# A change to a kernel

A Trainium2 kernel in raw Bass. Each change is traced through the code before it is run; then its result is given, and at the end why.

## The inputs

From the reference program:

~~~python
D_MODEL = 1024
BATCH = 1
SEQ = 512
DEPTH = 2
MEM_LEN = 256
Q_BLOCK = 128
NSA_Q_BLOCK = 32
N_BUCKETS = 32
MAX_DISTANCE = 128
RMS_EPS = 1e-6
ROPE_THETA = 10000.0
NEG_INF = -1e30
D_FF = 2816
A_HEADS = 8
A_KV = 2
A_GRP = A_HEADS // A_KV
A_DH = 64
CMP_LEN = 32
CMP_STRIDE = 16
SLC_LEN = 64
SLC_TOP = 16
WIN = 512
FORCE_BONUS = 1e3
B_HEADS = 8
B_DH = 64
IDX_HEADS = 8
IDX_DH = 32
IDX_TOPK_MAX = 256
C_HEADS = 8
C_Q_RANK = 256
C_KV_RANK = 128
C_DN = 64
C_DR = 32
C_DV = 64
D_HEADS = 4
D_DH = 64
D_DV = 128
X_HEADS = 4
X_DH = 128
N_BIAS_HEADS = A_HEADS + B_HEADS + D_HEADS
EV_SIZES = (A_HEADS * A_DH, 6 * A_KV * A_DH, 3 * A_HEADS,
            B_HEADS * B_DH, B_DH, B_DH, IDX_HEADS * IDX_DH, IDX_DH, IDX_HEADS)
EV_IN = sum(EV_SIZES)
EV_OUT = A_HEADS * A_DH + B_HEADS * B_DH
OD_SIZES = (C_Q_RANK, C_KV_RANK, C_DR, D_HEADS * 2 * D_DH, D_HEADS * 2 * D_DH, D_HEADS * D_DV)
OD_IN = sum(OD_SIZES)
OD_OUT = C_HEADS * C_DV + D_HEADS * D_DV
~~~

The reference program's inputs, by name, type and shape:

~~~text
x: float32 [1, 512, 1024]
mem: float32 [1, 256, 1024]
rel_bias_table: float32 [32, 20]
norm_pre: float32 [2, 4, 1024]
norm_post: float32 [2, 4, 1024]
mem_norm: float32 [2, 1024]
ffn_wg: float32 [2, 2, 1024, 2816]
ffn_wu: float32 [2, 2, 1024, 2816]
ffn_wd: float32 [2, 2, 2816, 1024]
ev_w_in: float32 [1, 1024, 2240]
ev_cmp_pe: float32 [1, 2, 32, 64]
ev_cmp_w: float32 [1, 2, 32, 64, 64]
ev_w_out: float32 [1, 1024, 1024]
od_w_in: float32 [1, 1024, 1952]
od_q_norm: float32 [1, 256]
od_kv_norm: float32 [1, 128]
od_w_uq: float32 [1, 256, 768]
od_w_ukv: float32 [1, 128, 1024]
od_lambda: float32 [1, 4, 64]
od_subln: float32 [1, 128]
od_w_out: float32 [1, 1024, 1024]
xa_wq: float32 [2, 1024, 512]
xa_wkv: float32 [2, 1024, 1024]
xa_wo: float32 [2, 512, 1024]
~~~

## The kernel

This version passes the check below. Parts that the changes do not touch are left out, as marked.

~~~python
import math
import numpy as np
import concourse.bass as bass
from concourse import mybir
F32, F32R, BF16, I32 = mybir.dt.float32, mybir.dt.float32r, mybir.dt.bfloat16, mybir.dt.int32
ACT, ALU, AXIS = mybir.ActivationFunctionType, mybir.AluOpType, mybir.AxisListType
P = 128
D, T, MEM, DFF, DEPTH = 1024, 512, 256, 2816, 2
KC = D // P
NT = T // P
MT = MEM // P
FC = DFF // P
BUCKETS, MAX_DIST = 32, 128
A_HEADS, B_HEADS, C_HEADS, D_HEADS, X_HEADS = 8, 8, 8, 4, 4
BIAS_HEADS = A_HEADS + B_HEADS + D_HEADS
DH, IDX_HEADS, IDX_DH, TOPK = 64, 8, 32, 128
# ... lines 17 to 19 left out
DN, DR, DV = 64, 32, 128
# ... lines 21 to 24 left out
LINE = T + P - 1
# ... lines 26 to 29 left out
HALF = (slice(0, T // 2), slice(T // 2, T))
# ... lines 31 to 35 left out
TAIL_POOL, TAIL_DVE = (1, 3, 5), (0, 2, 4, 6, 7)
N_LOGIT, N_PROB, N_PROBT = 3, 5, 3
IDX_RING = 4
# ... lines 39 to 46 stand in the diff
LAST_RSQRT = {(6, 0): 2, (6, 1): 2, (6, 2): 2, (7, 0): 4}
DOWN_TILES = (8, 7, 7)
EV_IN, OD_IN = 19, 16
IQ, IK, VG, KB, QB, KCMP, VCMP, KS, VS, KW, VW, QA = 0, 2, 3, 4, 5, 9, 10, 11, 12, 13, 14, 15
# ... lines 51 to 93 left out
def build(nc, a):
    UNIT, CHUNK, N_UNITS = plan()
# ... lines 96 to 98 left out
    class Region:
        def __init__(self, at):
            self.at = at
        def put(self, name, shape, dt):
            size = int(np.prod(shape[1:])) * (2 if dt == BF16 else 4)
            t = nc.alloc_sbuf_tensor_at(name, shape, dt, offset=self.at)
            self.at += -(-size // LINE_BYTES) * LINE_BYTES
            assert self.at <= nc.sbuf_usable_end, (name, self.at)
            return t
# ... lines 108 to 134 left out
    at_var = keep.at
# ... lines 136 to 138 left out
    gate = [m.put(f"gate{j}", [P, T], F32) for j in range(2)]
# ... lines 140 to 145 left out
    ev = m.put("ev_proj", [P, EV_IN, T], F32)
# ... lines 147 to 152 left out
    at = m.at
    ev_sets = m.put("ev_sets", [P, N_SETS, SET], F32)
    m.at = at + 9 * 4 * T
    vc_odd = m.put("v_cmp_odd", [P, P], F32)
    cmp_stat = m.put("cmp_stat", [P, 3, NT, 2], F32)
    m.at = at + 10 * 4 * T
    cmp_probT = m.put("cmp_probT", [P, NT * P // 2], F32)
    m.at = at + 11 * 4 * T
    n = Region(at)
    cmp_w = n.put("cmp_w", [P, 2, CMP_LEN // 2, DH], F32)
    cmp_x = n.put("cmp_x", [P, 2, CMP_LEN // 2, 2, N_CMP], F32)
    vcT = n.put("v_cmpT", [DH, 2, N_CMP], F32)
# ... lines 165 to 169 left out
    at = m.at
    n = Region(at + 6144)
# ... lines 172 to 180 stand in the diff
    dv = m.put("diff_v", [P, D_HEADS, NT, P], F32)
    od_bufs = attention_buffers(m, "od")
# ... lines 183 to 186 left out
    at = m.at
    od_strip = [m.put(f"od_strip{j}", [P, T], F32) for j in range(3)]
    n = Region(at)
# ... lines 190 to 192 left out
    at = m.at
    diff_o = m.put("diff_o", [P, D_HEADS, T], F32)
    diff_sq = m.put("diff_sq", [P, D_HEADS, T], F32)
    od_y = Region(at).put("od_y", [P, KC, T], F32)
    mla_sets = Region(at_od + (OD_IN + D_HEADS) * 4 * T).put("mla_sets", [P, N_SETS, SET], F32)
    n = Region(at_od)
# ... lines 199 to 201 left out
    m = Region(at_var)
# ... lines 203 to 219 left out
    lines_dram = nc.dram_tensor("bias_lines", [BIAS_HEADS, LINE + 1], F32, kind="Internal").ap()
    line_rows = nc.dram_tensor("bias_line_rows", [BIAS_HEADS, P, LINE + 1], F32, kind="Internal").ap()
    bank = [nc.alloc_psum_tensor(f"bank{b}", [P, 512], F32) for b in range(8)]
    B_STAT, B_RT = 4, 5
    B_T, B_O = (6, 7), (3, 4)
# ... lines 225 to 230 left out
    def bank_of(name, c, half=0):
        kind = name.rstrip("0123")
        if kind in ("up", "ev_in", "od_in") and c == R:
# ... lines 234 to 241 left out
        half, c = divmod(i, KC)
# ... lines 243 to 249 left out
    B_S = [(0, 1, 2, 5), (0, 1, 2, 5), (2, 5), (0, 1, 2), (0, 1, 2, 5)]
    sems = {}
    def sem(name):
        sems.setdefault(name, nc.alloc_semaphore(name))
        return sems[name]
# ... lines 255 to 259 left out
    chunk_out = sem("chunk_out")
# ... lines 261 to 283 left out
    krope_in = sem("krope_in")
    k_hi_done = sem("k_hi_done")
# ... lines 286 to 291 stand in the diff
    exp_done = sem("exp_done")
    probT_done = sem("probT_done")
# ... lines 294 to 297 left out
    idx_done = sem("idx_done")
    relu_done = sem("relu_done")
# ... lines 300 to 306 stand in the diff
    job_scaled = sem("job_scaled")
    bank_turned = sem("bank_turned")
    bank_copied = [sem(f"bank_copied{b}") for b in range(3)]
# ... lines 310 to 344 left out
    for kind, k in [("pre", 0), ("post", 1), ("pre", 1), ("mem", 0), ("post", 2), ("pre", 2), ("post", 3), ("pre", 3),
                    ("post", 4), ("pre", 4), ("post", 5), ("pre", 5), ("cq", 0), ("ckv", 0), ("sub", 0), ("mem", 1),
                    ("post", 6), ("pre", 6), ("post", 7), ("pre", 7), ("post", 8)]:
# ... lines 348 to 357 left out
    for kind, k in [("post", 1), ("mem", 0), ("post", 2), ("post", 3), ("post", 4), ("post", 5), ("mem", 1), ("post", 6),
                    ("post", 7), ("post", 8)]:
# ... lines 360 to 379 left out
    STRIPS = {0: (ev_heads, ev_strip, [sem(f"ev_strip_in{j}") for j in range(4)], 2),
              2: (list(range(A_HEADS + B_HEADS, BIAS_HEADS)), od_strip, [sem(f"od_strip_in{j}") for j in range(3)], 1)}
    EV_POS = {h: k for k, h in enumerate(ev_heads)}
    def kind_of(job):
        phase, (kind, h, i) = job
# ... lines 385 to 388 left out
        s.update(sums=None, opens=True, closes=True, turns=True)
        if kind.startswith("diff"):
            e = int(kind[-1])
            s.update(q=od[64 * e:64 * e + DH, DQ + h, q], k=od[64 * e:64 * e + DH, DK + h, 0:w], strip=h,
                     v=[dv[:, h, j, :] for j in range(i + 1)], parts=[(0, w, od_strip[h % 3][:, off:off + w], None)],
                     out=(h, slice(0, P), q), turns=e > 0, sums=diff_sum[:, 0, NT * h + i:NT * h + i + 1])
        else:
            s.update(q=xq[:, h, q], k=xkv[:, h, :], scale=-P ** -0.5, w=MEM, blocks=MT,
                     v=[xv[:, h, j, :] for j in range(MT)], parts=[(0, MEM, zero[:, 0:1].to_broadcast([P, MEM]), None)],
                     out=(h, slice(0, P), q), strip=None)
# ... lines 399 to 403 left out
    BUFS = [None, x_bufs, od_bufs, None, x_bufs]
    INFO = [[kind_of((p, job)) for job in jobs] for p, jobs in enumerate(JOBS)]
    n_turns = 0
    for infos in INFO:
        for n, info in enumerate(infos):
            info["turn"] = n_turns
            n_turns += info["turns"]
            after = infos[n + 1]["out"][0] if n + 1 < len(infos) else None
# ... lines 412 to 427 stand in the diff
            job.update(q=mla_q[0:DN + DR, h, tok], k=mla_k[0:DN + DR, h, 0:w],
                       v=[mla_v[:, j, DN * h:DN * h + DN] for j in range(i + 1)])
        job["bias"] = od_causal[:, off:off + w] if kind == "mla" else ev_strip[k % 4][:, off:off + w]
        return job
    GROUPS = {}
    n_bank = n_drain = n_exp = n_coef = n_scaled = n_turn_bank = n_out = n_cmp = 0
    n_copied = [0, 0, 0]
    for phase, names in attention_groups().items():
        GROUPS[phase] = []
        drained, n_quad = [0, 0, 0], 0
        for n, (kind, f, short) in enumerate(names):
            g = dict(kind=kind, f=f, short=short, opens=n == 0 or names[n - 1][1] != f,
                     ends=n + 1 == len(names) or names[n + 1][1] != f)
            g.update(bank0=n_bank, drain0=n_drain, exp0=n_exp, coef0=n_coef, scaled0=n_scaled, turn0=n_turn_bank,
                     out0=n_out, copied0=tuple(n_copied), drained=tuple(drained))
            if kind == "cmp":
                g.update(banks=[[]], n=n_cmp, strip=2 * f + 1)
                n_cmp, n_bank, n_drain, n_exp, n_turn_bank, n_out = (n_cmp + 1, n_bank + 1, n_drain + 1, n_exp + 1,
                                                                     n_turn_bank + 1, n_out + 1)
# ... lines 447 to 458 stand in the diff
                    n_copied[b] += 1
                g.update(set=(ev_sets if phase == 0 else mla_sets)[:, n_quad % N_SETS, :],
# ... lines 461 to 469 stand in the diff
    quad_stat = [t[:].rearrange("p j k -> p (j k)") for t in (neg_max, row_sum, coef)]
    cmp_max, cmp_sum, cmp_coef = (cmp_stat[:, k, :, :] for k in range(3))
    fill_of, fill_end, n_fill = [], {}, 8 * OD_FIRST
    for at_step, count in enumerate(OD_FILL):
        fill_of.append([divmod(n, KC) for n in range(n_fill, n_fill + count)])
# ... lines 475 to 484 left out
    def strip_group(phase, s, size):
        return max(info["strip"] // size for info in INFO[phase][:s + 1])
# ... lines 487 to 506 stand in the diff
            def load(j, src, cols):
                sp.dma_start(raw[j][:, 0:cols], src).then_inc(raw_loaded[j], 16)
# ... lines 509 to 565 left out
        def _(pool):
# ... lines 567 to 569 left out
            def split(j, cols, u, loaded, free):
# ... lines 571 to 576 left out
                pool.tensor_tensor(w_lo[j][:, 0:cols], raw[j][:, 0:cols], w_hi[j][:, 0:cols].bitcast(F32),
                                   ALU.subtract).then_inc(split_done, 1)
# ... lines 579 to 620 left out
            def projection(name, n, s):
# ... lines 622 to 625 left out
                elif s:
# ... lines 627 to 635 left out
            def q_parts(k0, k1):
                if k0 == 0:
# ... lines 638 to 656 stand in the diff
                    pool.wait_ge(chunk_out, CHUNK["ev_in"] + VCMP + 1)
                    pool.wait_ge(aux_in, AUX["ev"])
                kv, g, odd = n // 4, n // 2 % 2, n % 2
                e = slice(DH * g, DH * g + DH)
                proj = ev[e, (KCMP, VCMP)[kv], :]
                blocks = bass.AP(proj.tensor, proj.offset + odd,
                                 [list(proj.ap[0]), [2, CMP_LEN // 2], [CMP_STRIDE, N_CMP]])
# ... lines 664 to 681 stand in the diff
                    pool.wait_ge(group_coef, g["coef0"] + 1)
                    rate = gates[:, :, 3 * g["f"]:3 * g["f"] + 13:12]
# ... lines 684 to 687 left out
            def cmp_shift(s):
                g = GROUPS[0][s]
                pool.wait_ge(job_drained, g["drain0"] + 1)
                pool.tensor_tensor(cmp_prob[:], cmp_logit[:], cmp_max.unsqueeze(3).to_broadcast([P, NT, 2, GC]),
                                   ALU.subtract).then_inc(cmp_shifted, 1)
            def quad_attention(phase, hooks):
                groups = GROUPS[phase]
                for s in range(len(groups) + 1):
                    if s:
                        scale(phase, s - 1)
                    if s < len(groups) and groups[s]["kind"] == "cmp":
                        cmp_shift(s)
                        pool.wait_ge(cmp_shifted, groups[s]["n"] + 1)
                    if s in hooks:
                        if s and groups[s - 1]["kind"] == "cmp":
                            pool.wait_ge(cmp_scaled, groups[s - 1]["n"] + 1)
                        pool.wait_ge(job_drained, groups[s]["drain0"] + 1)
                        hooks[s]()
            def even_projection():
                for k in range(R):
                    straight(UNIT["ev_in"] + k)
                pre_norm_halves(1)
                for k in range(R, EV_IN):
                    straight(UNIT["ev_in"] + k)
                    if k >= EV_IN - 4:
                        pool.wait_ge(split_done, UNIT["ev_in"] + k + 1)
                        cmp_tokens(2 * (k - EV_IN + 4))
# ... lines 715 to 724 stand in the diff
            units(UNIT["ev_out"], KC, 2)
            for n in range(2):
                if n == 1:
# ... lines 728 to 734 left out
                    for k in range(4):
                        rows = slice(DR * k, DR * k + DR)
                        pool.tensor_tensor(mla_q[DN:DN + DR, k, :], rope_x[0][rows, :], rope_x[1][rows, :],
# ... lines 738 to 755 left out
        def _(pe):
# ... lines 757 to 949 left out
            def attention(phase, hooks={}):
# ... lines 951 to 953 left out
                def logit(s):
                    j, info = j0 + s, infos[s]
                    banks = B_S[phase]
                    if s >= len(banks):
                        pe.wait_ge(logit_done, j - len(banks) + 1)
                    if phase == 2 and s == 1:
                        pe.wait_ge(mla_ready, 3)
                    if phase in (1, 4) and (s < len(banks) or s % NT == 0):
                        name = f"xq{0 if phase == 1 else 1}"
                        last = max(s // NT, (banks[s] - CHUNK[name]) % R if s < 3 else 0)
                        pe.wait_ge(chunk_out, CHUNK[name] + last + 1)
# ... lines 965 to 982 left out
                def output(s):
# ... lines 984 to 987 left out
                    chunk, features, tokens = info["out"]
                    pe.wait_ge(probT_copied, t + 1)
                    if chunk >= 2 and tokens.start == 0:
                        if phase == 2:
                            pe.wait_ge(sub_sq, chunk - 1)
                        else:
                            pe.wait_ge(lo_done, SPLIT[OUT_KEY[phase]] + chunk - 1)
# ... lines 995 to 1008 left out
            def quad_attention(phase, hooks={}):
                groups = GROUPS[phase]
                def logits(s):
                    g = groups[s]
                    if g["kind"] == "cmp":
                        if s == 0:
                            pe.wait_ge(rows_done, V_ROWS["ev_v"] + 2 + 2)
                            pe.wait_ge(chunk_out, CHUNK["ev_in"] + EV_IN - 2)
                        else:
                            pe.wait_ge(job_drained, g["drained"][0])
                        for i in range(NT):
# ... lines 1020 to 1037 stand in the diff
                            pe.wait_ge(chunk_out, CHUNK["ukv"] + k + 1)
                        if phase == 3 and s == 1 and b == 0:
                            pe.wait_ge(q_nope, 4 + 4 + R)
                            pe.wait_ge(chunk_out, CHUNK["ukv"] + R)
# ... lines 1042 to 1062 stand in the diff
                        pe.wait_ge(rows_done, V_ROWS["ev_v"] + 2 + 7)
                    for b, jobs in enumerate(g["banks"]):
                        if g["copied0"][b]:
                            pe.wait_ge(bank_copied[b], g["copied0"][b])
                        out = bank[QB_TURN[b]]
                        if g["kind"] == "cmp":
# ... lines 1069 to 1072 left out
                        for job in jobs:
                            pe.wait_ge(job_scaled, g["scaled0"] + g["jobs"].index(job) + 1)
                            for k in range(job["i"] + 1):
                                to, frm = job["bank_cols"].start + P * k, job["cols"].start + P * k
                                mm = pe.transpose(out[:, to:to + P], g["set"][:, frm:frm + P], ident[:])
                        mm.then_inc(bank_turned, 1)
                def output(s):
                    g = groups[s]
# ... lines 1081 to 1085 left out
                    if g["kind"] == "cmp":
                        pe.wait_ge(bank_copied[0], g["copied0"][0] + 1)
                        for i in range(NT):
                            mm = pe.matmul(to[:, P * i:P * i + P], (vc, vc_odd)[i % 2][:],
                                           cmp_probT[:, P * (i // 2):P * (i // 2) + P], start=i == 0, stop=False,
                                           skip_group_check=True)
                        mm.then_inc(group_out, 1)
# ... lines 1093 to 1103 stand in the diff
                                frm = job["cols"].start + P * k
                                mm = pe.matmul(to[job["rows"], job["tok"]], job["v"][k], g["probT"][:, frm:frm + P],
                                               start=g["opens"] and at == 0 and k == 0,
                                               stop=g["ends"] and k == last, skip_group_check=True)
                                if at and k == last:
                                    mm.then_inc(group_out, 1)
                n = len(groups)
# ... lines 1111 to 1119 left out
            def out_projection(name, s, mem, heads, order):
# ... lines 1121 to 1124 left out
                for k, tile in enumerate(order):
# ... lines 1126 to 1150 left out
            def even_mixer(s):
# ... lines 1152 to 1162 left out
                def index_logits(n):
# ... lines 1164 to 1166 left out
                    for j in range(4):
                        e = slice(IDX_DH * j, IDX_DH * j + IDX_DH)
                        pe.matmul(bank[4 + j][:, 0:P * (i + 1)], ev[e, IQ + first // 4, P * i:P * i + P],
                                  ev[e, IK, 0:P * (i + 1)], start=True, stop=True).then_inc(idx_done, 1)
# ... lines 1171 to 1181 left out
                for k, src in enumerate((VS, VW)):
                    pe.wait_ge(chunk_out, c0 + src + 1)
                    turn_rows("ev_v", k, ev[:, src, :], NT)
                pe.wait_ge(aux_in, AUX["ev"])
                for kv in range(2):
                    pe.wait_ge(cmp_x_done, 4 * kv + 4)
# ... lines 1188 to 1233 left out
            def odd_mixer(s):
# ... lines 1235 to 1274 left out
                def value_rows(i):
                    tok = slice(P * i, P * i + P)
# ... lines 1277 to 1329 left out
        def _(act):
# ... lines 1331 to 1376 left out
            def first_half(s, name, y, c):
                src = bank[bank_of(name, c)][:, HALF[0]]
# ... lines 1379 to 1381 left out
            def last_square(s, name, c):
                src = bank[bank_of(name, c, 1)][:, HALF[1]]
# ... lines 1384 to 1399 left out
            def squares(s, name, y, n0=0, n1=KC):
                key = ("post", s)
                last_unit = UNIT[name] + LAST_UNITS[name.rstrip("0123")]
                for c in range(n0, n1):
                    src = y[:, c, :]
                    if c == KC - 1:
                        act.wait_ge(unit_done, last_unit)
                        src = bank[(CHUNK[name] + c) % R][:]
# ... lines 1408 to 1439 left out
            def copy_rows(key, k, dst, tiles, frm=None):
                n = TURN[key] + k
                act.wait_ge(turned, n + 1)
                src = bank[B_T[n % 2] if frm is None else frm][:, 0:P * tiles].rearrange("p (i t) -> p i t", i=tiles)
                act.activation(dst, src, ACT.Copy).then_inc(rows_done, 1)
            def load_strip(phase, k):
                heads, bufs, strip_in, _ = STRIPS[phase]
                src = bass.AP(line_rows.tensor, P * (LINE + 1) * heads[k] + P - 1, [[LINE, P], [1, T]])
# ... lines 1448 to 1451 left out
            def attention(phase, hooks={}, early={}):
                infos, j0 = INFO[phase], JOB0[phase]
                logits, _, probTs = BUFS[phase]
                if phase in STRIPS:
                    heads, bufs, _, size = STRIPS[phase]
# ... lines 1457 to 1483 left out
                def output_leaves(s):
                    f = infos[s]["out"][0]
                    act.wait_ge(pv_done, infos[s]["turn"] + 1)
                    src = bank[B_O[f % 2]]
# ... lines 1488 to 1490 left out
                    else:
                        act.activation(h_hi[:, f, :], src[:], ACT.Copy).then_inc(hi_done, 1)
# ... lines 1493 to 1503 left out
            def quad_attention(phase, hooks={}):
                groups = GROUPS[phase]
                def exp(s, n):
                    g = groups[s]
                    act.wait_ge(job_drained, g["drain0"] + n + 1)
# ... lines 1509 to 1515 left out
                def copy(s, b):
# ... lines 1517 to 1522 left out
                    else:
                        jobs = g["banks"][b]
                        to, w = g["probT"][:, jobs[0]["cols"].start:jobs[-1]["cols"].stop], jobs[-1]["bank_cols"].stop
                    act.activation(to, bank[QB_TURN[b]][:, 0:w], ACT.Copy).then_inc(bank_copied[b], 1)
# ... lines 1527 to 1531 left out
                def high(s):
                    g = groups[s]
                    act.wait_ge(group_out, g["out0"] + 2)
                    act.activation(h_hi[:, g["f"], :], bank[B_O[g["f"] % 2]][:], ACT.Copy).then_inc(hi_done, 1)
# ... lines 1536 to 1560 left out
            def memory(n, split_key):
# ... lines 1562 to 1564 left out
                for c in range(KC):
                    g = G_MEM + KC * n + c
                    act.activation(mem_hi[:, c, :], mem_sb[:, c, :], ACT.Copy, scale=gains[:, g:g + 1]).then_inc(hi_done, 1)
# ... lines 1568 to 1571 left out
            def memory_r(n):
                act.wait_ge(r_turned, SQ["mem", n]["rt"] + 1)
                act.activation(r_mem[:], bank[B_RT][:, 0:MEM], ACT.Copy).then_inc(r_copied, 1)
            def even_mixer(s):
# ... lines 1576 to 1583 left out
                act.activation(gates[:], ev_v[:, 2, :, DH:DH + 3 * A_HEADS], ACT.Exp, scale=-1.0).then_inc(gate_exp, 1)
                for k in range((NT - 1) * IDX_HEADS):
                    i = 1 + k // IDX_HEADS
                    act.wait_ge(idx_done, k + 1)
                    if k >= IDX_RING:
                        act.wait_ge(idx_added, k - IDX_RING + 1)
                    act.activation(relu[k % IDX_RING][:, 0:P * (i + 1)], bank[4 + k % 4][:, 0:P * (i + 1)],
# ... lines 1591 to 1607 stand in the diff
                act.wait_ge(cmp_done, 1)
                for g in range(2):
                    act.activation(kc[DH * g:DH * g + DH, GC * g:GC * g + N_CMP], bank[4][0:DH, N_CMP * g:N_CMP * g + N_CMP],
                                   ACT.Copy).then_inc(rows_done, 1)
                act.wait_ge(cmp_done, 2)
                act.activation(vcT[:], bank[5][0:DH, 0:2 * N_CMP], ACT.Copy).then_inc(rows_done, 1)
                act.wait_ge(cmp_done, 3)
                for g in range(2):
                    cols = slice(DH * g, DH * g + DH)
                    for at, to in ((GC * g, vc), (DH + GC * g, vc_odd)):
                        act.activation(to[at:at + N_CMP, cols], bank[4][0:N_CMP, P + DH * g:P + DH * g + DH],
                                       ACT.Copy).then_inc(rows_done, 1)
# ... lines 1620 to 1629 left out
            def odd_mixer(s):
# ... lines 1631 to 1639 left out
                for k in range(2):
                    act.wait_ge(mla_ready, k + 1)
                    act.activation(cq_hi[:, k, :], od[:, CQ + k, :], ACT.Copy).then_inc(hi_done, 1)
                copy_rows("dv", 0, dv[:, 0, :, :], NT)
                act.wait_ge(mla_ready, 3)
                act.activation(ckv_hi[:], od[:, CKV, :], ACT.Copy).then_inc(hi_done, 1)
# ... lines 1646 to 1654 left out
                for i in range(1, NT):
                    act.wait_ge(v_made, i)
                    act.activation(mla_v[:, i, :], bank[4 + i][:], ACT.Copy).then_inc(q_nope, 1)
                for k in range(4):
                    up_ready(act, 1, k)
                    src = bank[(b0 + k) % R]
                    act.activation(mla_q[0:DN, 2 * k + 1, :], src[DN:P, :], ACT.Copy).then_inc(chunk_out, 1)
                    act.activation(mla_q[0:DN, 2 * k, :], src[0:DN, :], ACT.Copy).then_inc(q_nope, 1)
                act.wait_ge(v_made, NT)
                act.activation(mla_v[:, 0, :], bank[4][:], ACT.Copy).then_inc(q_nope, 1)
                for k in range(4):
                    up_ready(act, 2, k)
                    act.activation(mla_k[0:DN, 2 * k, :], bank[(b0 + k) % R][0:DN, :], ACT.Copy).then_inc(q_nope, 1)
                def sub_high(h):
                    act.wait_ge(sub_normed, h + 1)
                    act.activation(h_hi[:, 4 + h, :], diff_o[:, h, :], ACT.Copy).then_inc(sub_hi, 1)
# ... lines 1671 to 1685 left out
            act.activation(lines[:, 0:512], bank[6][0:BIAS_HEADS, :], ACT.Copy).then_inc(rows_done, 1)
            act.activation(lines[:, 512:LINE + 1], bank[7][0:BIAS_HEADS, 0:LINE + 1 - 512], ACT.Copy).then_inc(rows_done, 1)
# ... lines 1688 to 1693 left out
            act.activation(ident_bf[:], ident[:], ACT.Copy).then_inc(lam_exp, 1)
            act.wait_ge(lines_out, 16)
            rows = bass.AP(lines_dram.tensor, 0, [[LINE + 1, BIAS_HEADS], [0, P], [1, LINE + 1]])
            act.dma_start(line_rows, rows).then_inc(lines_out, 16)
# ... lines 1698 to 1706 left out
        def _(dve):
# ... lines 1708 to 1832 left out
            def leave_pair(name, p):
                dve.wait_ge(unit_done, UNIT[name] + 2 * p + 2)
                src = bank[(CHUNK[name] + p) % R][:].rearrange("p (k t) -> p k t", k=2)
# ... lines 1836 to 1860 left out
            def ffn(s, f):
                u0, c0 = UNIT[f"up{f}"], CHUNK[f"up{f}"]
                def pair(i, first, p, gate_bank):
                    k, n = 4 * first + 2 * p, 2 * first + p
                    dve.wait_ge(unit_done, 4 * i + u0 + k + 1)
                    dve.tensor_tensor(gate[p][:], bank[gate_bank][:], r_sb[:], ALU.mult).then_inc(chunk_out, 1)
# ... lines 1867 to 1870 left out
                    dve.tensor_tensor(up[p][:], gate[p][:], up[p][:], ALU.mult).then_inc(prod_done, 1)
# ... lines 1872 to 1874 left out
                    dve.tensor_tensor(act_lo[:, 2 * i + n, :], up[p][:], act_hi[:, 2 * i + n, :].bitcast(F32),
                                      ALU.subtract).then_inc(act_done, 1)
# ... lines 1877 to 1884 left out
            def memory(n):
                key = ("mem", n)
                for c in range(KC):
                    g = G_MEM + KC * n + c
                    dve.wait_ge(hi_done, SPLIT[f"mem{n}"] + c + 1)
                    dve.scalar_tensor_tensor(mem_lo[:, c, :], mem_sb[:, c, :], gains[:, g:g + 1],
                                             mem_hi[:, c, :].bitcast(F32), ALU.mult, ALU.subtract).then_inc(lo_done, 1)
# ... lines 1892 to 1896 left out
            def attention(phase, hooks={}):
                infos, j0 = INFO[phase], JOB0[phase]
                logits = BUFS[phase][0]
                banks = B_S[phase]
                n, strips_seen = len(infos), [0]
                def logit(s):
                    j, info = j0 + s, infos[s]
                    if phase in STRIPS:
                        _, bufs, strip_in, _ = STRIPS[phase]
# ... lines 1906 to 1917 left out
                def invert(s):
# ... lines 1919 to 1922 left out
                    dve.reciprocal(coef[:, j % 8, 0:k],
                                   row_sum[:, j % 8, 0:k]).then_inc(coef_done, 1 if infos[s]["sums"] is None else 2)
# ... lines 1925 to 1939 left out
                def low(s):
                    f = infos[s]["out"][0]
                    dve.wait_ge(hi_done, SPLIT[OUT_KEY[phase]] + f + 1)
                    dve.tensor_tensor(h_lo[:, f, :], bank[B_O[f % 2]][:], h_hi[:, f, :].bitcast(F32),
                                      ALU.subtract).then_inc(lo_done, 1)
# ... lines 1945 to 1954 left out
            def quad_attention(phase, hooks={}):
                groups, strips_seen = GROUPS[phase], [0]
                def strips_in(last):
                    for k in range(strips_seen[0], last + 1):
                        dve.wait_ge(STRIPS[0][2][k % 4], 16 * (k // 4 + 1))
                        strips_seen[0] = k + 1
                def drain(s, b):
# ... lines 1962 to 1968 stand in the diff
                        dve.tensor_tensor_reduce(
                            out=g["set"][:, job["cols"]], in0=bank[QB_LOGIT[b]][:, job["bank_cols"]], in1=job["bias"],
                            scale=Q_SCALE[phase], scalar=3e38, op0=ALU.add, op1=ALU.min,
                            accum_out=quad_stat[0][:, slot:slot + 1]).then_inc(job_drained, 1)
# ... lines 1973 to 1979 stand in the diff
                            at = 2 * GC * i + GC * e
                            ins = dve.tensor_tensor_reduce(
                                out=cmp_logit[:, i, e, 0:n], in0=bank[QB_LOGIT[0]][:, at:at + n],
                                in1=ev_strip[(2 * g["f"] + e) % 4][:, off:off + CMP_STRIDE * (n - 1) + 1:CMP_STRIDE],
                                scale=Q_SCALE[0], scalar=3e38, op0=ALU.add, op1=ALU.min, accum_out=cmp_max[:, i, e:e + 1])
                    ins.then_inc(job_drained, 1)
                def invert(s):
                    g = groups[s]
                    if g["kind"] == "cmp":
# ... lines 1989 to 1993 left out
                    slots = slice(g["slot"], g["slot"] + 4)
                    dve.reciprocal(quad_stat[2][:, slots], quad_stat[1][:, slots]).then_inc(group_coef, 1)
                def scale(s):
                    g = groups[s]
                    if g["kind"] == "cmp":
# ... lines 1999 to 2005 left out
                            ins = dve.tensor_scalar(out, out, r, job["gate"], ALU.mult, ALU.mult)
                        ins.then_inc(job_scaled, 1)
                def low(s):
                    f = groups[s]["f"]
                    dve.wait_ge(hi_done, SPLIT[OUT_KEY[phase]] + f + 1)
                    dve.tensor_tensor(h_lo[:, f, :], bank[B_O[f % 2]][:], h_hi[:, f, :].bitcast(F32),
                                      ALU.subtract).then_inc(lo_done, 1)
# ... lines 2013 to 2030 left out
            def even_mixer(s):
# ... lines 2032 to 2047 left out
                dve.wait_ge(aux_in, AUX["ev"])
# ... lines 2049 to 2096 left out
            def odd_mixer(s):
# ... lines 2098 to 2102 left out
                for key, d, cs, g0, lo in ((("cq", 0), 2 * P, (CQ, CQ + 1), G_Q, (cq_lo[:, 0, :], cq_lo[:, 1, :])),
# ... lines 2104 to 2110 left out
                    for k, c in enumerate(cs):
                        hi = cq_hi[:, k, :] if key[0] == "cq" else ckv_hi[:]
# ... lines 2113 to 2129 left out
                for k in range(4):
                    rows = slice(DR * k, DR * k + DR)
# ... lines 2132 to 2195 left out
    half = DR // 2
# ... lines 2197 to 2214 left out
def kernel(x, mem, rel_bias_table, norm_pre, norm_post, mem_norm, ffn_wg, ffn_wu, ffn_wd,
# ... lines 2216 to 2232 left out
    sizes = (A_HEADS * DH, 12 * DH, 3 * A_HEADS, B_HEADS * DH, DH, DH, IDX_HEADS * IDX_DH, IDX_DH, IDX_HEADS)
    at = np.cumsum((0,) + sizes)
    qa, kva, ga, qb, kb, vb, iq, ik, iw = (w[:, at[n]:at[n + 1]] for n in range(9))
    pair = [qa[:, DH * h:DH * h + DH] for c in range(4) for h in (c, c + 4)]
# ... lines 2237 to 2239 left out
    rows = [w[DH * h:DH * h + DH] for c in range(4) for h in (c, c + 4)] + [w[A_HEADS * DH:]]
# ... lines 2241 to 2269 left out
~~~

## The check

Each version is built for the chip and then run in the instruction-level simulator with its race detector on. The run must end, and the outputs must be finite and agree with the reference within bounds. A version can fail by a data race, a semaphore race, a deadlock, NaN or inf, wrong values, a read of memory that it has not written, or a refusal by the build. The simulator fills memory that was never written with NaN and refuses most reads of bytes that still belong to an earlier tile.

## Change 1, to the kernel above

~~~diff
--- before.py
+++ after.py
@@ -39,8 +39,10 @@
 SCALE_AT, TURN_AT, OUT_AT = 3, 4, 6
 Q_TURN, Q_OUT, Q_LEAVE = 2, 3, 4
 QB_LOGIT, QB_TURN = (0, 1, 2), (5, 6, 7)
-N_SETS, SET, Q_RING = 3, 2 * (NT + 1) * P, 8
-EV_Q = {1: 2, 2: 3, 3: 4, 4: 5, 6: 6, 7: 7, 8: 8, 9: 9, 11: 10, 12: 11, 17: 12, 18: 13, 20: 14, 21: 15}
+N_SETS, SET, Q_RING = 3, 2 * (NT + 1) * P, 4
+TILED = (((0, 0), (3, 0), (3, 1), (3, 2), (1, 0), (0, 1), (1, 1), (0, 2), (1, 2), (2, 0), (2, 1), (2, 2)),
+         ((0, 0), (3, 0), (3, 1), (0, 1), (3, 2), (1, 0), (0, 2), (1, 1), (2, 0), (2, 1), (1, 2), (2, 2)))
+EV_Q = {2: 1, 6: 2, 8: 3, 11: 4, 12: 5, 17: 6, 20: 7}
 EV_W = {13: (0, 0), 14: (0, 1), 16: (0, 2), 19: (1, 0), 22: (1, 1), 23: (1, 2)}
 OD_W = {1: (0, 0), 2: (0, 1), 3: (0, 2), 4: (1, 0), 5: (1, 1), 6: (1, 2)}
 SECOND_RSQRT = {(4, 1): 1, (4, 2): 1, (5, 0): 1, (5, 1): 1, (5, 2): 2, (6, 0): 1, (6, 1): 1, (6, 2): 2}
@@ -172,9 +174,11 @@
     relu = [n.put(f"relu{j}", [P, T], F32) for j in range(IDX_RING)]
     score = [ev[:, VG, :], sq[0][:], sq_sum[:]]
     ev_y = Region(at).put("ev_y", [P, KC, T], F32)
-    k_st = [[Region(at + 4096 * n + 2048 * p).put(f"k_st{n}_{p}", [P, T], F32R) for p in range(2)] for n in range(4)]
-    k_st.append([Region(at_var + 2048 * c).put(f"k_st4_{c}", [P, T], F32R) for c in (KCMP, VCMP)])
-    q_st = [Region(at_var + 2048 * j).put(f"q_st{j}", [P, T], F32R) for j in (0, 1, 2, 3, KS, VS, KW, VW)]
+    k_parts = [[Region(at + 4096 * n + 2048 * p).put(f"k_{n}_{p}", [P, T], F32R) for p in range(2)] for n in range(2)]
+    k_parts.append([Region(at_var + 2048 * c).put(f"k_2_{p}", [P, T], F32R) for p, c in enumerate((KCMP, VCMP))])
+    q_slots = (0, 1), (2, 3), (KS, VS), (KW, VW)
+    q_parts_of = [[Region(at_var + 2048 * c).put(f"q_{j}_{p}", [P, T], F32R) for p, c in enumerate(q_slots[j])]
+                  for j in range(Q_RING)]
     m = Region(at_var)
     at_od = m.at
     od = m.put("od_proj", [P, OD_IN, T], F32)
@@ -286,6 +290,7 @@
     k_lo_pool = sem("k_lo_pool")
     q_hi_done = sem("q_hi_done")
     q_lo_done = sem("q_lo_done")
+    short_done = sem("short_done")
     cmp_x_done = sem("cmp_x_done")
     qk_done = sem("qk_done")
     logit_done = sem("logit_done")
@@ -300,7 +305,7 @@
     idx_added = sem("idx_added")
     cmp_zero = sem("cmp_zero")
     cmp_done = sem("cmp_done")
-    bank_logits = sem("bank_logits")
+    bank_logits = [sem(f"bank_logits{b}") for b in range(3)]
     job_drained = sem("job_drained")
     job_exp = sem("job_exp")
     group_coef = sem("group_coef")
@@ -412,16 +417,17 @@
             info["ends"] = after != info["out"][0]
     def quad_job(kind, f, e, i):
         w, off, tok = P * (i + 1), T - P - P * i, slice(P * i, P * i + P)
-        job = dict(i=i, w=w, tok=tok, rows=slice(DH * e, DH * e + DH), mask=None, k_lo=None, strip=None, gate=None)
+        job = dict(i=i, w=w, tok=tok, rows=slice(DH * e, DH * e + DH), mask=None, strip=None, gate=None)
         if kind in ("slc", "win"):
             b, h, k = ("slc", "win").index(kind), f + 4 * e, 2 * f + e
-            n = 2 * b + e
-            job.update(q=q_st[k % Q_RING][:, tok], k=k_st[n][0][:, 0:w], k_lo=k_st[n][1][:, 0:w], strip=k,
+            job.update(q=[t[job["rows"], tok] for t in q_parts_of[f % Q_RING]],
+                       k=[t[job["rows"], 0:w] for t in k_parts[b]], strip=k,
                        v=[ev_v[:, b, j, DH * e:DH * e + DH] for j in range(i + 1)],
                        gate=gates[:, i, 3 * h + b + 1:3 * h + b + 2])
         elif kind == "dsa":
             k = A_HEADS + 2 * (f - 4) + e
-            job.update(q=q_st[k % Q_RING][:, tok], k=k_st[4][0][:, 0:w], k_lo=k_st[4][1][:, 0:w], strip=k,
+            job.update(q=[t[job["rows"], tok] for t in q_parts_of[f % Q_RING]],
+                       k=[t[job["rows"], 0:w] for t in k_parts[2]], strip=k,
                        v=[ev_v[:, 2, j, 0:DH] for j in range(i + 1)], mask=taken_mask[:, i - 1, 0:w] if i else None)
         else:
             h = 2 * f + e
@@ -447,12 +453,14 @@
                 n_copied[0] += 1
                 drained[0] = n_drain
             else:
-                g["jobs"] = [quad_job(kind, f, e, i) for i in (short, NT - 1 - short) for e in range(2)]
+                sizes = (short, NT - 1 - short) if kind == "mla" else (NT - 1 - short, short)
+                g["jobs"] = [quad_job(kind, f, e, i) for i in sizes for e in range(2)]
                 at = 0
                 for job in g["jobs"]:
                     job["cols"] = slice(at, at + job["w"])
                     at += job["w"]
-                g["banks"] = [g["jobs"][0:2], g["jobs"][2:3], g["jobs"][3:4]]
+                cuts = (0, 2, 3, 4) if kind == "mla" else (0, 1, 2, 4)
+                g["banks"] = [g["jobs"][cuts[b]:cuts[b + 1]] for b in range(3)]
                 for b, jobs in enumerate(g["banks"]):
                     for k, job in enumerate(jobs):
                         job["bank_cols"] = slice(k * job["w"], (k + 1) * job["w"])
@@ -461,9 +469,10 @@
                          probT=probT_sets[:, n_quad % 2, :], slot=4 * (n_quad % 4),
                          strip=max(job["strip"] or 0 for job in g["jobs"]))
                 n_quad += 1
+                g["tiled"] = n_quad
                 n_bank, n_turn_bank = n_bank + 3, n_turn_bank + 3
                 n_drain, n_exp, n_scaled, n_out = n_drain + 4, n_exp + 4, n_scaled + 4, n_out + 2
-                drained = [n_drain - 2, n_drain - 1, n_drain]
+                drained = [n_drain - 4 + cut for cut in cuts[1:]]
             n_coef += 1
             GROUPS[phase].append(g)
     Q_SCALE = {0: -DH ** -0.5, 3: -(DN + DR) ** -0.5}
@@ -487,20 +496,13 @@
     def first_of(phase, s, size):
         group = strip_group(phase, s, size)
         return group if s == 0 or strip_group(phase, s - 1, size) < group else None
-    def q_chunk(g):
-        return QA + g // 2 if g < A_HEADS else QB + (g - A_HEADS) // 2
+    def q_chunk(f):
+        return QA + f if f < A_HEADS // 2 else QB + f - A_HEADS // 2
     def up_ready(engine, unit, k):
         if k < 3:
             engine.wait_ge(mla_chunk, 3 * unit + k + 1)
         else:
             engine.wait_ge(unit_done, UNIT["uq"] + unit + 1)
-    def k_rows(n):
-        e = DH * (n % 2)
-        return ev[e:e + DH, (KS, KW)[n // 2], :]
-    def q_head(g):
-        chunk, e = q_chunk(g), DH * (g % 2)
-        other = DH - e
-        return ev[e:e + DH, chunk, :], q_st[g % Q_RING][e:e + DH, :], q_st[g % Q_RING][other:other + DH, :]
     with nc.Block() as block:
         @block.sync
         def _(sp):
@@ -638,19 +640,19 @@
                     pool.wait_ge(relu_done, (NT - 1) * IDX_HEADS)
                     pool.wait_ge(rows_done, V_ROWS["vg"] + 1)
                 for k in range(k0, k1):
-                    src, hi, lo = q_head(k)
-                    if k == 3:
+                    src, (hi, lo) = ev[:, q_chunk(k), :], q_parts_of[k % Q_RING]
+                    if k == 1:
                         pool.wait_ge(mask_done, 1)
-                    if k == 4:
+                    if k == 2:
                         pool.wait_ge(rows_done, V_ROWS["ev_v"] + 2)
                     if k >= Q_RING:
-                        last = max(n for n, g in enumerate(GROUPS[0]) if g["kind"] != "cmp" and k - Q_RING in
-                                   [job["strip"] for job in g["jobs"]])
-                        pool.wait_ge(bank_logits, GROUPS[0][last]["bank0"] + 3)
+                        last = max(n for n, g in enumerate(GROUPS[0]) if g["kind"] != "cmp" and g["f"] == k - Q_RING)
+                        for b in range(3):
+                            pool.wait_ge(bank_logits[b], GROUPS[0][last]["copied0"][b] + 1)
                     pool.wait_ge(chunk_out, CHUNK["ev_in"] + q_chunk(k) + 1)
-                    pool.tensor_scalar(hi, src, 1.0, 0.0, ALU.mult, ALU.add).then_inc(q_hi_done, 1)
+                    pool.tensor_scalar(hi[:], src, 1.0, 0.0, ALU.mult, ALU.add).then_inc(q_hi_done, 1)
                     pool.wait_ge(q_hi_done, k + 1)
-                    pool.tensor_tensor(lo, src, hi.bitcast(F32), ALU.subtract).then_inc(q_lo_done, 1)
+                    pool.tensor_tensor(lo[:], src, hi[:].bitcast(F32), ALU.subtract).then_inc(q_lo_done, 1)
                     pool.wait_ge(q_lo_done, k + 1)
             def cmp_tokens(n):
                 if n == 0:
@@ -664,18 +666,11 @@
                 pe_ = cmp_pe[e, kv, odd:CMP_LEN:2].unsqueeze(2).to_broadcast([DH, CMP_LEN // 2, N_CMP])
                 pool.tensor_tensor(cmp_x[DH * odd:DH * odd + DH, kv, :, g, :], blocks, pe_, ALU.add).then_inc(cmp_x_done, 1)
                 pool.wait_ge(cmp_x_done, n + 1)
-            def k_low(n0, n1):
-                for n in range(n0, n1):
-                    pool.wait_ge(k_hi_done, 2 * n + 2)
-                    e = slice(DH * (n % 2), DH * (n % 2) + DH)
-                    for half in range(2):
-                        pool.tensor_tensor(k_st[n][1][DH * half:DH * half + DH, :], k_rows(n),
-                                           k_st[n][0][e, :].bitcast(F32), ALU.subtract).then_inc(k_lo_pool, 1)
-                        pool.wait_ge(k_lo_pool, 2 * n + half + 1)
-            def kb_low():
-                pool.wait_ge(k_hi_done, 9)
-                pool.tensor_tensor(k_st[4][1][:], ev[:, KB, :], k_st[4][0][:].bitcast(F32), ALU.subtract).then_inc(k_lo_pool, 1)
-                pool.wait_ge(k_lo_pool, 9)
+            def k_low(n):
+                hi, lo = k_parts[n]
+                pool.wait_ge(k_hi_done, n + 1)
+                pool.tensor_tensor(lo[:], ev[:, (KS, KW, KB)[n], :], hi[:].bitcast(F32), ALU.subtract).then_inc(k_lo_pool, 1)
+                pool.wait_ge(k_lo_pool, n + 1)
             def scale(phase, s):
                 g = GROUPS[phase][s]
                 if g["kind"] == "cmp":
@@ -715,10 +710,10 @@
                         cmp_tokens(2 * (k - EV_IN + 4) + 1)
             ffn(0, 0)
             even_projection()
-            k_low(0, 2)
-            q_parts(0, 2)
-            k_low(2, 4)
-            kb_low()
+            k_low(0)
+            q_parts(0, 1)
+            k_low(1)
+            k_low(2)
             hooks = {s: lambda k=k: q_parts(k, k + 1) for s, k in EV_Q.items()}
             hooks.update({s: lambda k=k, part=part: split_part(UNIT["ev_out"] + k, part) for s, (k, part) in EV_W.items()})
             quad_attention(0, hooks)
@@ -1020,18 +1015,18 @@
                             mm = pe.matmul(bank[QB_LOGIT[0]][:, 2 * GC * i:2 * GC * i + 2 * GC],
                                            ev[:, QA + g["f"], P * i:P * i + P], kc[:], start=i == 0, stop=i == NT - 1,
                                            skip_group_check=True)
-                        mm.then_inc(bank_logits, 1)
+                        mm.then_inc(bank_logits[0], 1)
                         return
                     if phase == 0 and g["short"] == 0:
-                        pe.wait_ge(q_lo_done, g["strip"] + 1)
+                        pe.wait_ge(q_lo_done, g["f"] + 1)
                         if g["f"] in (0, 4):
-                            pe.wait_ge(k_lo_pool, {"slc": 4, "win": 8, "dsa": 9}[g["kind"]])
+                            pe.wait_ge(k_lo_pool, {"slc": 1, "win": 2, "dsa": 3}[g["kind"]])
                     if g["kind"] == "dsa" and g["f"] == 4:
                         pe.wait_ge(mask_done, NT - 1)
-                    masked = []
+                    if phase == 0:
+                        tiled_logits(s)
+                        return
                     for b, jobs in enumerate(g["banks"]):
-                        if phase == 0 and s == 1 and b:
-                            pe.wait_ge(chunk_out, CHUNK["ev_in"] + EV_IN - 2 + b)
                         if phase == 3 and s == 0:
                             k = (QB_LOGIT[b] - CHUNK["ukv"]) % R
                             pe.wait_ge(q_nope, 4 + 4 + k + 1)
@@ -1042,21 +1037,33 @@
                         if g["drained"][b]:
                             pe.wait_ge(job_drained, g["drained"][b])
                         for n, job in enumerate(jobs):
-                            out = bank[QB_LOGIT[b]][:, job["bank_cols"]]
-                            mm = pe.matmul(out, job["q"], job["k"], start=n == 0, stop=job["k_lo"] is None,
-                                           skip_group_check=True)
-                            if job["k_lo"] is not None:
-                                mm = pe.matmul(out, job["q"], job["k_lo"], start=False, stop=job["mask"] is None,
-                                               skip_group_check=True)
-                        if jobs[0]["mask"] is None and not masked:
-                            mm.then_inc(bank_logits, 1)
-                        else:
-                            masked.append((b, jobs))
-                    for b, jobs in masked:
-                        for job in jobs:
+                            mm = pe.matmul(bank[QB_LOGIT[b]][:, job["bank_cols"]], job["q"], job["k"], start=n == 0,
+                                           stop=True, skip_group_check=True)
+                        mm.then_inc(bank_logits[b], 1)
+                def tiled_logits(s):
+                    g = groups[s]
+                    if s == 1:
+                        pe.wait_ge(chunk_out, CHUNK["ev_in"] + EV_IN)
+                    if g["drained"][2]:
+                        pe.wait_ge(job_drained, g["drained"][2])
+                    home = {n: b for b, jobs in enumerate(g["banks"]) for n in range(4) if g["jobs"][n] in jobs}
+                    masked = [b for b, jobs in enumerate(g["banks"]) if jobs[0]["mask"] is not None]
+                    for n, term in TILED[g["short"]]:
+                        job, b = g["jobs"][n], home[n]
+                        if (n, term) == (2, 0):
+                            pe.wait_ge(short_done, g["tiled"])
+                        mm = pe.matmul(bank[QB_LOGIT[b]][:, job["bank_cols"]], job["q"][term == 2], job["k"][term == 1],
+                                       start=term == 0 and n != 2, stop=term == 2 and b not in masked,
+                                       skip_group_check=True)
+                        if (n, term) == (3, 2):
+                            mm.then_inc(short_done, 1)
+                        elif term == 2 and b not in masked:
+                            mm.then_inc(bank_logits[b], 1)
+                    for b in masked:
+                        for job in g["banks"][b]:
                             mm = pe.matmul(bank[QB_LOGIT[b]][:, job["bank_cols"]], ident_bf[:], job["mask"], start=False,
                                            stop=True, skip_group_check=True)
-                        mm.then_inc(bank_logits, 1)
+                        mm.then_inc(bank_logits[b], 1)
                 def turn(s):
                     g = groups[s]
                     if phase == 0 and s == 0:
@@ -1093,11 +1100,8 @@
                         return
                     for at in (0, 2):
                         pair = g["jobs"][at:at + 2]
-                        if at == 0:
-                            pe.wait_ge(bank_copied[0], g["copied0"][0] + 1)
-                        else:
-                            pe.wait_ge(bank_copied[1], g["copied0"][1] + 1)
-                            pe.wait_ge(bank_copied[2], g["copied0"][2] + 1)
+                        for b in [b for b, jobs in enumerate(g["banks"]) if any(job in jobs for job in pair)]:
+                            pe.wait_ge(bank_copied[b], g["copied0"][b] + 1)
                         last = pair[0]["i"]
                         for k in range(last + 1):
                             for job in pair:
@@ -1591,17 +1595,14 @@
                                    ACT.Relu).then_inc(relu_done, 1)
                 c0 = CHUNK["ev_in"]
                 def k_high(n):
-                    for half in range(2):
-                        act.activation(k_st[n][0][DH * half:DH * half + DH, :], k_rows(n), ACT.Copy).then_inc(k_hi_done, 1)
+                    act.activation(k_parts[n][0][:], ev[:, (KS, KW, KB)[n], :], ACT.Copy).then_inc(k_hi_done, 1)
                 act.wait_ge(chunk_out, c0 + KS + 1)
                 k_high(0)
                 act.wait_ge(idx_added, (NT - 1) * IDX_HEADS)
+                act.wait_ge(chunk_out, c0 + KW + 1)
                 k_high(1)
-                act.wait_ge(chunk_out, c0 + KW + 1)
+                act.wait_ge(cmp_x_done, 8)
                 k_high(2)
-                k_high(3)
-                act.wait_ge(cmp_x_done, 8)
-                act.activation(k_st[4][0][:], ev[:, KB, :], ACT.Copy).then_inc(k_hi_done, 1)
                 for b in range(2):
                     copy_rows("ev_v", b, ev_v[:, b, :, :], NT)
                 act.wait_ge(cmp_zero, 4)
@@ -1962,7 +1963,7 @@
                     g = groups[s]
                     if phase == 0:
                         strips_in(g["strip"])
-                    dve.wait_ge(bank_logits, g["bank0"] + b + 1)
+                    dve.wait_ge(bank_logits[b], g["copied0"][b] + 1)
                     for job in g["banks"][b]:
                         n = g["jobs"].index(job)
                         slot = g["slot"] + n
@@ -1973,7 +1974,7 @@
                 def cmp_drain(s):
                     g = groups[s]
                     strips_in(g["strip"])
-                    dve.wait_ge(bank_logits, g["bank0"] + 1)
+                    dve.wait_ge(bank_logits[0], g["copied0"][0] + 1)
                     for i in range(NT):
                         n, off = 8 * i + 7, T - P - P * i + CMP_LEN - 1
                         for e in range(2):
~~~

### Trace

1. The diff, hunk by hunk.
 - Constants: `Q_RING` 8 to 4, new `TILED`, shorter `EV_Q`.
 - SBUF: `k_st`/`q_st` become `k_parts` (3 hi/lo pairs) and `q_parts_of` (4 hi/lo pairs).
 - Semaphores: `short_done` is new; `bank_logits` becomes three semaphores.
 - `quad_job`: operands become lists of half-height tiles, 64 partitions each.
 - Groups: phase 0 puts the long jobs first, with cuts (0,1,2,4); `g["tiled"]` is new; `drained` comes from the cuts.
 - Helpers: `q_chunk` takes f; `k_rows` and `q_head` are removed.
 - Pool: `q_parts` and `k_low` are rewritten, and `kb_low` is removed.
 - PE: cmp increments `bank_logits[0]`; `tiled_logits` replaces the phase 0 loop; `output` waits per bank.
 - ACT: three full-height `k_high` copies.
 - DVE: drains wait on `bank_logits[b]`.

2. Arithmetic of the split. `job["q"][term == 2]` and `job["k"][term == 1]` give hi·hi, hi·lo and lo·hi over 64 rows. Only lo·lo is dropped, a second-order term. For dsa, rows 64:128 of KB must hold the key as well. The old code multiplied stacked `[hi; lo]` query halves by the full `ev[:, KB, :]`, so both halves already had to hold it. For slc/win the old `k_rows` took `e:e+DH` of KS/KW, which is `job["rows"]`. Closed.

3. SBUF lifetimes. Query ring 0 takes slots 0 and 1 (IQ), and `q_parts` waits for all 24 `relu_done` first. Ring 1 takes IK and VG: VG is `score[0]`, and k == 1 waits `mask_done` 1. Ring 2 takes KS and VS: k == 2 waits for `V_ROWS["ev_v"] + 2`, and Pool's `k_low(0)` has read KS behind `k_hi_done` 1. Ring 3 takes KW and VW, after `k_low(1)`, which ends in its own `k_lo_pool` wait. `k_parts[2]` takes KCMP and VCMP: ACT waits `cmp_x_done` 8, and Pool's low part follows ACT's high part. `k_parts[0]` and `[1]` cover at..at+8191, as the first two old pairs did, and `k_high(1)` still follows the `idx_added` wait. Closed.

4. Counts of the key and query semaphores. ACT raises `k_hi_done` to 1, 2, 3, and Pool waits n+1. Pool raises `k_lo_pool` to 1, 2, 3, and PE waits 1 for slc, 2 for win, 3 for dsa. `q_lo_done` reaches f+1, and PE waits `g["f"] + 1`. First trip f=0 waits 1, middle f=4 waits 5, last f=7 waits 8. `attention_groups` is left out, so the full hook order cannot be replayed. Each reuse (k=4..7) waits for the last non-cmp group of f=k-4, on all three banks. Nothing printed closes a cycle there.

5. Counts of `bank_logits[b]`. cmp adds 1 to bank 0 and to `n_copied[0]`; each quad group adds 1 to every bank and to every `n_copied[b]`. Hence `copied0[b] + 1` is the right target. With cmp at s=0 and a quad group at s=1, bank 0's targets are 1 and 2, while banks 1 and 2 start at 1. In the masked case the increment is moved to the mask matmul, once per bank. The numbers match.

6. Can two row tiles meet in one bank within a group? Jobs 0 and 2 use rows 0:64, jobs 1 and 3 rows 64:128. Bank 0 holds job 0, bank 1 job 1, bank 2 jobs 2 and 3. The Trainium skill (PSUM page) says that different row tiles must not access one bank at the same time. Only bank 2 is shared, and (2,0) waits `short_done` ≥ `g["tiled"]`, which (3,2) raises on completion. `n_quad` starts at 0, so the targets are 1, 2, 3 and so on. Closed.

7. Accumulation bits in bank 2. (3,0) starts and clears the bank's bits; job 2 never starts, but its columns are disjoint and its bits clear, so its first term overwrites. In both `TILED` rows (3,0) precedes (2,0). Closed.

8. Reuse of the logit banks between groups. The old loop waited per bank: `if g["drained"][b]: pe.wait_ge(job_drained, g["drained"][b])`. `tiled_logits` waits once: `if g["drained"][2]: pe.wait_ge(job_drained, g["drained"][2])`. After a quad group `drained = [n_drain - 4 + cut for cut in cuts[1:]]`, so entry 2 is the largest and covers all three banks. After a cmp group only `drained[0] = n_drain` is updated. Does entry 2 still cover bank 0 then?

9. By hand. At s=0 (cmp) `drained` is [0,0,0]. Afterwards `n_drain` is 1 and the list is [1,0,0]. At s=1 the quad group stores `drained` = (1,0,0). Entry 2 is 0, so the `if` skips the wait altogether. The first entry of either `TILED` row is (0,0), a start matmul into `bank[QB_LOGIT[0]]`, bank 0. cmp put its logits in that same bank, and DVE reads them in `cmp_drain` from `bank[QB_LOGIT[0]][:, at:at + n]`, raising `job_drained` to 1 only after the last read.

10. Does another wait of PE at s=1 imply that drain? `q_lo_done` ≥ 1 comes from Pool's `q_parts(0, 1)`, issued before `quad_attention`. `k_lo_pool` ≥ 1 comes from `k_low(0)`, likewise earlier. `chunk_out` ≥ `CHUNK["ev_in"] + EV_IN` concerns the last projection chunks leaving their banks; the lines that raise it are only partly printed, but the old code used them for banks 1 and 2 alone and kept a separate drained wait for bank 0. `short_done` sits at (2,0), after (0,0). Turns and outputs of earlier groups do not exist yet at s=1. None of the printed waits depends on `cmp_drain(0)`.

11. A later cmp, for another f, behaves alike: entry 2 holds the count before cmp, so the next quad group waits only for drains older than cmp's. PE's turns there trail by `Q_TURN` = 2 groups, so their `job_scaled` waits concern older groups. The PE queue keeps its own matmuls in order, but does not hold a matmul for DVE's reads.

12. Timing: DVE can begin `cmp_drain` only once `bank_logits[0]` reaches 1, just when PE is free to issue (0,0). It then makes 8 reads (4 i by 2 e). The Trainium skill (PSUM page) states that a TensorE write beside a VectorE read in one bank and quadrant is a collision and is not arbitrated; here the start matmul also overwrites columns still to be read.

13. Remaining places. `output` waits `bank_copied` for each bank that holds one of the pair: bank 2 for the short pair, banks 0 and 1 for the long one. For cmp, PE waits `drained[0]`, which is the right entry for bank 0. Phase 3 keeps cuts (0,2,3,4) and per-bank waits. The `hi[:]`/`lo[:]` operands are SBUF tiles, legal for Pool. These close.

14. Weighing. The collapsed wait in step 9 loses the order between cmp's drain of bank 0 and the next group's first write to it, from s=1 on. It needs no special schedule to be unordered, so the race detector should meet it first; corrupted compressed-branch logits would be its consequence. The one reserve is that the elided `chunk_out` lines might order the pair at s=1, yet the later cmp groups would stay open. The forecast is a data race on PSUM bank 0.

Verdict before the run: it fails with a data race (chance of passing: 5 in 100).

### Result

The version failed with a data race.

~~~text
PsumBankConflict: PSUM bank conflict (core 0): DVE READ(bank0) and the earlier PE WRITE(bank0) both use PSUM bank 0, partitions 0-31, and nothing orders them: the earlier instruction is PE instruction #2318 and engine DVE is only synchronized with PE instructions through #2310.
Prior Instruction I-4699 :  PE Matmult out=[dt.float32@bank0_set:[[512, 128], [1, 512]]] in=[dt.float32r@k_0_0_115_set:[[512, 64], [1, 512]], dt.float32r@q_0_1_122_set+384:[[512, 64], [1, 128]]] start_tensor_calc=False stop_tensor_calc=True tile_size=(64, 128) tile_position=(0, 0)  update:S[bank_logits0]++1
Current Instruction I-14994 : DVE TENSOR_TENSOR_REDUCE_ADD_MIN wait:S[bank_logits0]>=1 out=[dt.float32@cmp_logit_93_set:[[256, 128], [1, 7]], dt.float32@cmp_stat_97_set:[[24, 128], [1, 1]]] in=[dt.float32@bank0_set:[[512, 128], [1, 7]], dt.float32@ev_strip0_104_set+415:[[512, 128], [16, 7]], 300000000000000000000000000000000000000, -0.125] isa_opcode=174 verify=True op_name=TENSOR_TENSOR_REDUCE_ADD_MIN rd1_en=True subdim=0 shape=CustomDveShape.TTSS imm2=0.0 row=2 perf_max=0 stateful=False 
~~~

## Trying a fix

Step 9 holds. PE #2318 is the `(0, 2)` entry for i=3 (`k_0_0`, `q_0_1`+384) and writes bank0; the DVE reader is `cmp_drain`, strip offset 415, ordered only through #2310. The repair must wait for the largest `drained` entry, since cmp raises only entry 0.

~~~diff
--- before.py
+++ after.py
@@ -1045,6 +1045,6 @@
                     if s == 1:
                         pe.wait_ge(chunk_out, CHUNK["ev_in"] + EV_IN)
-                    if g["drained"][2]:
-                        pe.wait_ge(job_drained, g["drained"][2])
+                    if max(g["drained"]):
+                        pe.wait_ge(job_drained, max(g["drained"]))
                     home = {n: b for b, jobs in enumerate(g["banks"]) for n in range(4) if g["jobs"][n] in jobs}
                     masked = [b for b, jobs in enumerate(g["banks"]) if jobs[0]["mask"] is not None]
~~~

After cmp the largest entry is entry 0, the count at which `cmp_drain` ends; after a quad group it is entry 2, as before. So the write to bank 0 follows every cmp read, at s=1 and later. The old loop waited for the same cmp count, so a deadlock is unlikely. The remaining risk is a fault hidden behind this one, in the reordered hooks or the new row tiles. Chance of passing: 82 in 100.

The patched version passed the check.

The run confirms that the cmp drain is now ordered before the next group's writes and that no deadlock or hidden fault shows in the check; the patched version was not run on a chip. The patch cures the fault. "The repair must wait for the largest `drained` entry" is too strong: a wait for entry 0 before bank 0's first write, beside the existing one, would also do. It gives up no part of the change, and no other printed place needs mending.

## Why change 1 failed

A count kept per bank can stand for all banks only if it is the largest, unless another wait covers the banks with larger counts. The printed bookkeeping breaks this after a cmp group, which advances bank 0's entry alone. Before the change each bank waited for its own entry, so bank 0 was protected.

A chip would be harmed (not run). The PSUM page of the Trainium skill says a TensorE write beside a VectorE read in one bank and quadrant is not arbitrated, and the start matmul also overwrites logits not yet read.

The trace in hindsight. The forecast was right, and step 9 decided it. The message settles step 10's doubt: the `chunk_out` wait did not order the pair. Step 9 points at (0,0) as the first unordered write; the message names the later (0,2) of the same group, which fits.

Step 13 is false as worded: "bank 2 for the short pair, banks 0 and 1 for the long one". That holds in phase 0 only. The mla groups keep the short pair first with cuts (0,2,3,4), so bank 0 serves the short pair and banks 1 and 2 the long one; the waits are still correct.

Steps 5 and 9 took a cmp group at s=0, whose order comes from the left-out `attention_groups`; the message bears it out. Step 11 also used left-out code for the turn lag.

To carry over. When per-bank waits are merged into one, check for every kind of preceding group that the chosen entry is the largest count, or that another wait covers the larger ones, above all for a kind that updates only one bank's entry.
